# A change to a kernel

A Trainium2 kernel in raw Bass. Each change is traced through the code before it is run; then its result is given, and at the end why.

## The inputs

From the reference program:

~~~python
D_MODEL = 1024
BATCH = 1
SEQ = 512
DEPTH = 1
N_META = 16
POOL_WIDTH = D_MODEL // 2
POOL_WINDOWS = (2, 4, 8, 16)
POOL_GROUP = POOL_WIDTH // len(POOL_WINDOWS)
N_HEADS = 8
HEAD_DIM = 64
ATTN_WIDTH = N_HEADS * HEAD_DIM
Q_BLOCK = 128
RMS_EPS = 1e-6
IN_SIZES = (POOL_WIDTH, POOL_WIDTH, ATTN_WIDTH, ATTN_WIDTH, ATTN_WIDTH, ATTN_WIDTH, N_HEADS, D_MODEL, D_MODEL)
N_IN = 2 * POOL_WIDTH + 4 * ATTN_WIDTH + N_HEADS + 2 * D_MODEL
N_HEADS_2 = D_MODEL // HEAD_DIM
N_SB_HEADS = N_HEADS_2 // 2
N_CA_HEADS = N_HEADS_2 - N_SB_HEADS
D_SB = N_SB_HEADS * HEAD_DIM
D_CA = N_CA_HEADS * HEAD_DIM
D_IN = 3 * D_SB + 3 * D_CA
D_FF = 4 * D_MODEL
CHUNK = 64
LEFT_CHUNKS = 8
BAND = (LEFT_CHUNKS + 1) * CHUNK
REL_CLIP = 128
N_REL = 2 * REL_CLIP + 1
EPS = 1e-6
NEG_INF = -1e30
_drawn_inputs = setup_inputs
def setup_inputs(seed=0):
    out = dict(first_inputs(seed))
    for name, value in second_inputs(seed + 1).items():
        if name != "x":
            out[name + "_2"] = value
    return out
def setup_inputs(seed=0):
    import zlib
    import numpy as np
    out = dict(_drawn_inputs(seed))
    spreads = {}
    factors = {'meta_tokens': 3.465,
     'norm_g': 6.23,
     'final_norm_g': 2.872,
     'g_norm1_2': 8.0,
     'g_q_2': 8.0,
     'g_k_2': 8.0,
     'rel_bias_2': 8.0,
     'g_norm2_2': 8.0,
     'b_ada_2': 3.408}
    for name, (base, spread) in spreads.items():
        noise = np.random.default_rng([zlib.crc32(name.encode()), seed]).standard_normal(out[name].shape)
        drawn = base * np.exp(spread * noise) if base else spread * noise
        out[name] = __import__('jax').numpy.asarray(drawn.astype(out[name].dtype))
    for name, factor in factors.items():
        out[name] = (out[name] * factor).astype(out[name].dtype)
    return out
~~~

## The kernel

This version passes the check below. Parts that the changes do not touch are left out, as marked.

~~~python
from contextlib import ExitStack
import concourse.bass as bass
from concourse import mybir
F32 = mybir.dt.float32
F32R = mybir.dt.float32r
ALU = mybir.AluOpType
ACT = mybir.ActivationFunctionType
AX = mybir.AxisListType
D = 1024
SEQ = 512
META = 16
TOK = META + SEQ
# ... lines 13 to 28 left out
        for kh in range(2):
# ... lines 30 to 37 left out
        for kh in (1, 0):
# ... lines 39 to 46 left out
FG, CA, SB = range(8), range(8, 16), range(16, 24)
LAST_J = {h: -1 if h in FG else 0 for h in range(24)}
def n_score(h, i):
    return 4 * h + 4 - i
# ... lines 51 to 66 left out
AGE = dict(logits=1, max=2, exp=3, rcp=4, norm=5, sig=1, scan=3, weight=4, ph=1, pl=2, half=1, both=2, oh=3, ol=4,
# ... lines 68 to 72 left out
        for _ in range(n):
# ... lines 74 to 76 left out
def program(nc, x, xcols, wall, wf, poolw, params, fng, wada, crow_in, rel, out):
# ... lines 78 to 84 left out
    W_VCA, W_CA, W_VSB, W_SB, W_O, W_MLP = 28, 30, 34, 36, 40, 44
# ... lines 86 to 95 left out
    before = {W_OUT + 3: ("up", 16), W_VCA: ("up", 16), W_VCA + 1: over[W_OUT + 1], W_CA: over[W_OUT + 2],
              W_CA + 1: over[W_VCA + 1], W_MLP: ("value", n_turn(23, 0)), W_MLP + 2: over[W_O + 2]}
    for w_ in range(NH, NW):
        before.setdefault(w_, over[w_ - NH])
    with ExitStack() as ctx:
        def sb(name, shape, dt=F32, where=ctx):
            return where.enter_context(nc.sbuf_tensor(name, shape, dt))
        psum = ctx.enter_context(nc.psum_tensor("psum", [128, 8, 512], F32))
        bank = [psum[:, i, :] for i in range(8)]
# ... lines 105 to 129 left out
        mod = sb("mod", [128, 48])
# ... lines 131 to 134 left out
        c_ng, c_ps, c_g1, c_g2, c_gqk, c_bf, c_bada = (prm[:, 0:8], prm[:, 8:12], prm[:, 12:20], prm[:, 20:28],
# ... lines 136 to 163 left out
        x1 = sb("x1", [128, 4, D], where=w1)
# ... lines 165 to 167 left out
        ml = sb("ml", [128, 8, SEQ], F32R, where=w1a)
# ... lines 169 to 174 left out
        qk = sb("qk", [128, 2, 2, SEQ], where=b2a)
# ... lines 176 to 187 left out
        sq = two
        w2 = ExitStack()
        x2 = sb("x1b", [128, 4, D], where=w2)
        xn2 = sb("xnb", [128, 2, D], where=w2)
# ... lines 192 to 197 left out
        d = sems("dma_", "q0", "q1", "w0", "w1", "w2", "small", "wf", "pw", "c", "cb0", "cb1", "wa0", "wa1", "wa2", "wa3",
                 "crow",
                 "x0", "x1", "x2", "x3", "gf", "g0", "g1", "gt0", "gt1", "x4", "x5", "x6", "x7", "bt0", "bt1", "kd0", "kd1", "out")
        t = sems("pe_", "half", "ss0", "rb", "zh", "v", "f", "tpc", "za", "qz", "ku", "y", "g", "up", "out", "tp1",
                 "vca", "pq", "ss", "vsb", "o", "tp2", "w1", "w2", "score", "turn", "value")
        a = sems("act_", "wh", "sq0", "hh0", "rb", "hn", "wfh", "v", "f", "crow", "za", "qh", "kh", "z", "u", "zs", "yh", "g", "mh",
# ... lines 204 to 210 stand in the diff
            if w in (W_OUT + 3, W_VCA):
                i = 4 * (w - W_OUT - 3)
                return tuple(y[:, i:i + 4, :].rearrange("p a b -> p (a b)") for y in (ah, al))
            if w == W_MLP:
                return wx[:, 0, :], wx[:, 1, :]
            return wh[:, w % NH, :], wl[:, w % NH, :]
# ... lines 217 to 219 left out
        f_qk = {p: m for m, (kind, p) in enumerate(ORDER_1) if kind == "qk"}
        beats_f, first_f = beats_of(pieces_of(FG), [0] * 16 + [1] * 112 + [1, 2] * 16,
                                    lambda x: 0 if x is None else 16 * (f_qk[x[1] // 2] + 1) + 7)
        steps_s = 188
        beats_s, first_s = beats_of(
            pieces_of(CA) + pieces_of(SB), [1, 1, 1, 1, 2] * 22 + [1, 1] + [1, 2] * 24 + [2] * 7 + [4] * 5 + [1] * 16,
# ... lines 226 to 228 left out
        for x_ in beats_f + beats_s:
            if x_ and x_[0] == "T":
                n_ = n_turn(x_[1], x_[2])
                bk_ = (3, 6)[n_ % 2]
                turn_bank[n_] = (bk_, had[bk_])
                had[bk_] = n_
# ... lines 235 to 248 left out
        def off(h, i):
            m = META if h in FG else 0
            return sum(m + 128 * (j + 1) for j in range(i))
        PT = {0: 0, 1: 512, 2: 896, 3: 1152, -1: 1280}
        def head(h):
            if h in FG:
# ... lines 255 to 257 left out
        def block_p(h, i):
            m = META if h in FG else 0
            o = off(h, i)
            return head(h)[0][:, o:o + m + 128 * (i + 1)]
        def score_bank(h, i):
            return (4, 5, 4)[i] if h in FG else (5, 4, 5, 4)[i]
        def scores_at(h, i):
            m, n = META if h in FG else 0, 128 * (i + 1)
# ... lines 266 to 268 left out
        def small(h, i):
            c = 56 + 4 * (n_score(h, i) % 16)
            return sm[:, c:c + 1], sm[:, c + 1:c + 2], sm[:, c + 2:c + 3]
        def n_sb(h, i):
            return n_score(h, i) - 64
# ... lines 274 to 278 left out
            uppers[w_], lowers[w_] = {0: (0,), 1: (1,), 2: (2,), 3: (3,)}, {1: (0,), 2: (1,), 4: (2,), 5: (3,)}
        uppers[W_VSB + 1], lowers[W_VSB + 1] = {4: (0,), 5: (1,), 6: (2,), 7: (3,)}, {5: (0,), 6: (1,), 7: (2, 3)}
        uppers[W_O + 1], lowers[W_O + 1] = {3: (0,), 4: (1,), 5: (2,), 6: (3,)}, {4: (0,), 5: (1,), 6: (2,), 7: (3,)}
        def upper_at(w, s_):
            return uppers.get(w, UPPER).get(s_, ()) if w + 1 < NW else ()
        def lower_at(w, s_):
# ... lines 285 to 291 stand in the diff
                for part_ in range(2):
                    n_ = 16 * p_ + 8 * sub_ + part_
# ... lines 294 to 300 stand in the diff
                return n - 184, 2
            m = (n - 160) % 12
            i, kt = (m // 4, 4 + m % 4) if m < 8 else ((m - 8) // 2, (m - 8) % 2)
            return 2 * ((n - 160) // 12) + i, kt
        def out_bank(h):
            return bank[2 if h in SB and h % 2 else 7]
# ... lines 307 to 329 left out
        def _(e):
# ... lines 331 to 344 left out
            def row_of_c(h):
                if h > 1:
                    e.wait_ge(v["score"], n_score(h - 2, 0))
                e.dma_start(cb[:, h % 2, :], crows[h:h + 1, :].to_broadcast([128, TOK])).then_inc(d[f"cb{h % 2}"], 16)
            def twice(p):
                _, _, *keys = stacks(p)
                for i, k in enumerate(keys):
                    if i < 2:
                        e.wait_ge(a["kh"], 2 * p + i + 1)
                    else:
                        e.wait_ge(v["kl"], 2 * p + i - 1)
# ... lines 356 to 371 left out
            for i in range(4):
                e.dma_start(x1[:, i, :], x[128 * i:128 * i + 128, :]).then_inc(d[f"x{i}"], 16)
            e.dma_start(gf[:, :], fng.to_broadcast([128, D])).then_inc(d["gf"], 16)
            loads_to(W_OUT + 3 + NR)
            for i in range(4):
                e.wait_ge(a["xk"], i + 1)
                e.dma_start(kept[i], x1[:, i, :]).then_inc(d[f"x{4 + i}"], 16)
            def table(h):
                if h > 9:
                    e.wait_ge(v["score"], n_score(h - 2, 0))
# ... lines 382 to 398 left out
            for i in range(4):
                e.wait_ge(d[f"x{4 + i}"], 32)
                e.dma_start(x2[:, i, :], kept[i]).then_inc(d[f"x{i}"], 16)
            loads_to(len(units))
        @block.scalar
        def _(e):
# ... lines 405 to 417 left out
            def first_unit(c, n, done):
                part = slice(512 * c, 512 * (c + n))
                e.dma_start(raw[:, 0, part], wall[0][:, part]).then_inc(d[done], 16)
            def h_raw(kt):
                e.wait_ge(d[f"x{kt}"], 16)
                if kt == 0:
                    e.wait_ge(d["small"], 16)
                e.activation(hh[:, kt, 0:TOK], xt[:, kt, :], ACT.Copy, scale=c_ng[:, kt:kt + 1]).then_inc(a["hh0"], 1)
# ... lines 426 to 429 left out
            def h_first(kt):
# ... lines 431 to 435 left out
                e.activation(hh[:, kt, 0:TOK], xt[:, kt, :], ACT.Copy, scale=c_ng[:, kt:kt + 1]).then_inc(a["hn"], 1)
            def values(i):
# ... lines 438 to 441 left out
                e.activation(v2[0:r, i, :, 0:64], bank[i if i < 4 else 7][0:r, :].rearrange("p (h c) -> p h c", h=8),
                             ACT.Copy, scale=sm[0:r, 48 + i:49 + i]).then_inc(a["v"], 1)
            e.dma_start(prm[:, :], params).then_inc(d["small"], 16)
# ... lines 445 to 481 left out
            e.activation(fe[:, :], fe[:, :], ACT.Exp, scale=-1.0).then_inc(a["f"], 1)
            e.wait_ge(a["f"], 2)
            e.activation(fe[:, :], fe[:, :], ACT.Ln, bias=1.0).then_inc(a["f"], 1)
# ... lines 485 to 498 left out
            def queries(p, src, scale, parts=(0, 1)):
                upper = stacks(p)
                if p > 1 and 0 in parts:
                    e.wait_ge(t["score"], 8 * p - 8)
                for i in parts:
                    e.activation(upper[i][64 * i:64 * i + 64, :], src[64 * i:64 * i + 64, :], ACT.Copy,
                                 scale=scale).then_inc(a["qh"], 1)
            def keys(p, src, parts=(0, 1)):
                _, _, *upper = stacks(p)
                for i in parts:
                    dst = upper[i][64 * i:64 * i + 64, :]
                    if p < 4:
                        dst = dst.rearrange("p (a b) -> p a b", a=2)
# ... lines 512 to 519 stand in the diff
                e.activation(block_p(h, i), block_p(h, i), ACT.Copy, scale=mx).then_inc(a["norm"], 1)
            def sigmoids(h, i):
                n = 128 * (i + 1)
                gg = gb[n_score(h, i) % 2]
                e.wait_ge(t["score"], n_score(h, i))
                e.wait_ge(t["turn"], n_turn(h - 2, 0))
                e.activation(block_p(h, i), scores_at(h, i), ACT.Sigmoid).then_inc(a["sig"], 1)
# ... lines 527 to 530 left out
                e.activation(gg[:, 512 - n:512], scores_at(h, i), ACT.Sigmoid, scale=-1.0).then_inc(a["sig1"], 1)
            def turned(h, j):
                _, ph, _, _, _ = head(h)
                rows, w_ = (128 if j >= 0 else META), 512 - 128 * max(j, 0)
                bk, _ = turn_bank[n_turn(h, j)]
                e.wait_ge(t["turn"], n_turn(h, j))
                if h == 8:
                    e.wait_ge(v["xn1"], 4)
                elif h > 0:
# ... lines 540 to 546 left out
            def out_upper(h):
                y = head(h)[4]
                if h in FG:
                    e.wait_ge(v["oz"], h // 2 + 1)
                else:
                    e.wait_ge(v["o"], h + 1)
                    e.wait_ge(t["vca"], 4)
                e.activation(ah[:, y, :], tmp[:, 1, :], ACT.Copy).then_inc(a["oh"], 1)
            def beat(flat, b_):
                def at(age):
                    return flat[b_ - age] if b_ >= age else None
                if (x_ := at(AGE["norm"])) and x_[0] == "S" and x_[1] not in SB:
                    normalize(*x_[1:])
                if ends(x_ := at(AGE["oh_fg"])) and x_[1] in FG and x_[1] % 2:
                    out_upper(x_[1])
                if ends(x_ := at(AGE["oh"])) and x_[1] not in FG and x_[1] % 2:
                    out_upper(x_[1])
                if (x_ := at(AGE["exp"])) and x_[0] == "S" and x_[1] not in SB:
                    exp(*x_[1:])
                if (x_ := at(AGE["sig"])) and x_[0] == "S" and x_[1] in SB:
                    sigmoids(*x_[1:])
                if (x_ := at(AGE["ph"])) and x_[0] == "T":
                    turned(*x_[1:])
                if ends(x_ := at(AGE["half"])):
                    half_out(x_[1])
            def pool_gate(p, part):
                if part == 0:
                    e.wait_ge(v["y"], p + 1)
                    e.activation(z_raw[p], z_raw[p], ACT.Sigmoid).then_inc(a["zs"], 1)
                else:
                    e.wait_ge(v["yz"], p + 1)
                    e.wait_ge(t["score"], n_score(7, 0))
# ... lines 579 to 648 left out
            def squares(i, part):
                n = 2 * i + part
                if part == 0:
                    e.wait_ge(v["x1"], 4 + i + 1)
                else:
                    e.wait_ge(v["yk"], i + 1)
                e.wait_ge(a["n1"], n) if n else e.wait_ge(v["tile"], 40)
                e.activation(products, scaled[:, i % 2, :] if part else x1[:, i, :], ACT.Square, scale=1.0 / 32,
                             accum_out=sm[:, 120 + n:121 + n]).then_inc(a["n1"], 1)
            def keep(i):
                e.wait_ge(g["rs1"], 3 * i + 3)
                e.activation(x1[:, i, :], scaled[:, i % 2, :], ACT.Copy, scale=sm[:, 128 + 2 * i:129 + 2 * i]).then_inc(a["xk"], 1)
            def h_upper(i, b):
                e.wait_ge(v["t1"], 2 * i + b + 1)
# ... lines 663 to 666 left out
            def vca(i):
                e.wait_ge(t["vca"], i + 1)
                e.activation(v_ca[:, i, :, 0:64], bank[VCA_BANK[i]].rearrange("p (h c) -> p h c", h=8),
                             ACT.Copy).then_inc(a["vca"], 1)
# ... lines 671 to 693 left out
            vca(0)
# ... lines 695 to 697 left out
            vca(1)
            h_upper(3, 0)
            h_upper(3, 1)
            upper(W_CA, 2)
            vca(2)
            upper(W_CA, 3)
            vca(3)
            e.preload_act_table_set("natural_log_exp_and_others")
# ... lines 706 to 722 stand in the diff
                        e.wait_ge(v["qn"], 2 * p - 7)
# ... lines 724 to 730 stand in the diff
                for b_ in range(first_s[n], first_s[n + 1]):
                    beat(beats_s, b_)
                if n < 64 and k % 8 == 7:
# ... lines 734 to 740 stand in the diff
                elif n in VSB_OUT:
                    i = VSB_OUT.index(n)
                    e.wait_ge(t["vsb"], i + 1)
                    if i == 0:
                        e.wait_ge(v["kl"], 16)
                    e.activation(v_sb[:, i, :, 0:64], bank[VSB_BANK[i]].rearrange("p (h c) -> p h c", h=8),
                                 ACT.Copy).then_inc(a["vsb"], 1)
                if 96 <= n < 176 and n - 96 in SB_UPPER:
                    for p, sub, part in SB_UPPER[n - 96]:
                        e.wait_ge(t["pq"], 8 + 2 * p + sub + 1)
                        if sub:
                            keys(8 + p, bank[0], (part,))
                        else:
                            if p == 1:
                                e.wait_ge(t["value"], n_turn(15, 0))
                            queries(8 + p, bank[1], 0.125, (part,))
            for b_ in range(first_s[steps_s], end_s):
                beat(beats_s, b_)
            def squares_2(ch, i):
                n = 4 * ch + i
                e.wait_ge(v["x2"], 2 * n + 2)
                e.wait_ge(a["n3"], n) if n else e.wait_ge(t["value"], n_turn(23, 0))
                e.activation(junk_2, x2[:, i, 512 * ch:512 * ch + 512], ACT.Square, scale=1.0 / 32,
                             accum_out=sm[:, 136 + n:137 + n]).then_inc(a["n3"], 1)
            def h_upper_2(i, b):
                e.wait_ge(v["t2"], 2 * i + b + 1)
# ... lines 767 to 794 left out
            def relu_sq(n):
# ... lines 796 to 798 left out
                else:
                    e.wait_ge(v["hl2"], 8)
# ... lines 801 to 806 left out
            for q in range(4):
# ... lines 808 to 821 left out
                for m in range(4):
                    w = W_MLP + 8 * q + 4 + m
                    for s_ in range(8):
                        slot(w, s_)
                        if q == 3 and m % 2 and s_ % 2:
                            ch, i = m // 2, s_ // 2
                            e.wait_ge(v["x3"], 2 * (24 + 4 * ch + i) + 2)
                            e.dma_start(out[128 * i:128 * i + 128, 512 * ch:512 * ch + 512],
                                        x2[:, i, 512 * ch:512 * ch + 512]).then_inc(d["out"], 16)
            e.wait_ge(d["out"], 16 * 8)
        @block.vector
        def _(e):
# ... lines 834 to 838 left out
            def sum_up(m):
# ... lines 840 to 842 left out
                if m == 40:
                    e.wait_ge(t["score"], n_score(23, 0))
                e.tensor_tensor_reduce(out=products, in0=src, in1=crow, scale=1.0, scalar=0.0, op0=ALU.mult,
                                       op1=ALU.add, accum_out=sm[:, m:m + 1]).then_inc(v["tile"], 1)
                if m in (23, 39, 47):
                    lo = {23: 0, 39: 24, 47: 40}[m]
                    e.wait_ge(v["tile"], m + 1)
                    e.tensor_tensor(mod[:, lo:m + 1], sm[:, lo:m + 1], c_bada[:, lo:m + 1], ALU.add).then_inc(v["mod"], 1)
                if m in (23, 39):
                    s_ = m // 24
                    e.wait_ge(v["mod"], s_ + 1)
                    e.scalar_tensor_tensor(cols[:, s_, :], mod[:, 24 * s_ + 8:24 * s_ + 16], 1.0, (c_g1, c_g2)[s_],
                                           ALU.add, ALU.mult).then_inc(v["ada"], 1)
# ... lines 856 to 860 left out
            def h_lower_raw(kt):
                e.wait_ge(a["hh0"], kt + 1)
                e.scalar_tensor_tensor(hl[:, kt, 0:TOK], xt[:, kt, :], c_ng[:, kt:kt + 1], hh[:, kt, 0:TOK].bitcast(F32),
                                       ALU.mult, ALU.subtract).then_inc(v["hl0"], 1)
            def normed_first(kt):
                e.wait_ge(a["rb"], 1)
                e.tensor_tensor(xt[:, kt, :], xt[:, kt, :], rs[:, :], ALU.mult).then_inc(v["xn0"], 1)
            def h_lower_first(kt):
                e.wait_ge(a["hn"], kt + 1)
                e.scalar_tensor_tensor(hl[:, kt, 0:TOK], xt[:, kt, :], c_ng[:, kt:kt + 1], hh[:, kt, 0:TOK].bitcast(F32),
                                       ALU.mult, ALU.subtract).then_inc(v["hn"], 1)
# ... lines 872 to 878 left out
            def add_squares(kt):
# ... lines 880 to 882 left out
                e.tensor_tensor(acc[:, :], sqs[:, 0, :] if kt == 1 else acc[:, :], sqs[:, kt % 2, :],
                                ALU.add).then_inc(v["acc"], 1)
# ... lines 885 to 902 left out
            e.tensor_scalar(sm[0:META, 52:53], bank[4][0:META, 8:9], 1.0 / D, EPS, ALU.mult,
                            ALU.add).then_inc(v["ss0"], 1)
            e.wait_ge(g["rs0"], 2)
            for i in range(4):
                e.tensor_scalar(dg[:, i, :], ident[:, :], sm[:, 48 + i:49 + i], None, ALU.mult).then_inc(v["dg"], 1)
            e.tensor_scalar(dg[0:META, 4, 0:META], ident[0:META, 0:META], sm[0:META, 52:53], None,
                            ALU.mult).then_inc(v["dg"], 1)
# ... lines 910 to 918 left out
            e.tensor_tensor(fa[:, 0:META], bank[6][:, 0:META], rs[:, 0:META], ALU.mult).then_inc(v["f"], 1)
            e.tensor_tensor(fa[:, META:TOK], bank[5], rs[:, META:TOK], ALU.mult).then_inc(v["f"], 1)
            e.wait_ge(v["f"], 2)
            e.tensor_scalar(fa[:, :], fa[:, :], c_bf, None, ALU.add).then_inc(v["f"], 1)
# ... lines 923 to 927 left out
            e.tensor_tensor_scan(fc[:, :], ones[:, 0:1].to_broadcast([128, TOK]), fa[:, :], 0.0, ALU.mult, ALU.add).then_inc(v["scan"], 1)
            def gate(n):
                e.wait_ge(t["za"], n + 1)
                e.tensor_tensor(za[:, n, :], bank[n % 2], rs[:, META:TOK], ALU.mult).then_inc(v["za"], 1)
            def silu(n):
                e.wait_ge(a["za"], n + 1)
                e.tensor_tensor(za[:, n, :], tmp[:, n % 2, :], za[:, n, :], ALU.mult).then_inc(v["za"], 1)
# ... lines 935 to 956 left out
            def queries(p, src, scale, parts=(0, 1)):
                both = stacks(p)
                for i in parts:
                    rows, other = slice(64 * i, 64 * i + 64), slice(64 - 64 * i, 128 - 64 * i)
                    e.wait_ge(a["qh"], 2 * p + i + 1)
                    e.scalar_tensor_tensor(both[i][other, :], src[rows, :], scale, both[i][rows, :].bitcast(F32),
                                           ALU.mult, ALU.subtract).then_inc(v["ql"], 1)
            def keys(p, src, parts=(0, 1)):
                _, _, *both = stacks(p)
                for i in parts:
                    rows = slice(64 * i, 64 * i + 64)
                    dst, upper_ = both[2 + i][rows, :], both[i][rows, :].bitcast(F32)
                    if p < 4:
                        dst, upper_ = (x_.rearrange("p (a b) -> p a b", a=2) for x_ in (dst, upper_))
                    e.wait_ge(a["kh"], 2 * p + i + 1)
# ... lines 972 to 978 stand in the diff
                        e.wait_ge(d[f"cb{h % 2}"], 16 * (h // 2 + 1))
                        if h > 1:
                            e.wait_ge(t["turn"], n_turn(h - 2, -1))
                        elif h == 0:
                            e.wait_ge(v["cc"], 1)
                            e.wait_ge(t["f"], 2)
                    e.scalar_tensor_tensor(block_p(h, i), scores_at(h, i), ccol[:, i, h:h + 1],
                                           cb[:, h % 2, 0:META + n], ALU.add, ALU.subtract).then_inc(v["score"], 1)
                else:
                    if i == 3:
                        e.wait_ge(g["bt"], h - 7)
# ... lines 990 to 1005 stand in the diff
                e.reciprocal(mx, su).then_inc(v["rcp"], 1)
            def sticks(h, i):
                n = 128 * (i + 1)
                gg = gb[n_score(h, i) % 2][:, 512 - n:512]
                e.wait_ge(g["mask1"], 2 * n_sb(h, i))
                e.tensor_tensor_scan(gg[:, ::-1], gg[:, ::-1], ones[:, 0:1].to_broadcast([128, n]), 1.0, ALU.mult,
                                     ALU.mult).then_inc(v["scan_s"], 1)
            def stick_weights(h, i):
# ... lines 1014 to 1017 left out
                e.tensor_tensor(block_p(h, i), block_p(h, i), gb[n_score(h, i) % 2][:, 513 - n:513],
                                ALU.mult).then_inc(v["pw"], 1)
            def turned(h, j):
                _, ph, pl, _, _ = head(h)
                rows, w_ = (128 if j >= 0 else META), 512 - 128 * max(j, 0)
                bk, _ = turn_bank[n_turn(h, j)]
# ... lines 1024 to 1027 left out
            def both_out(h):
# ... lines 1029 to 1032 left out
                e.tensor_tensor(tmp[par:par + 64, 1, :], out_bank(h)[0:64, :], tmp[0:64, 0, :],
                                ALU.add).then_inc(v["o"], 1)
            def out_gate(h):
                e.wait_ge(v["o"], h + 1)
                e.tensor_tensor(tmp[:, 1, :], tmp[:, 1, :], za[:, h // 2, :], ALU.mult).then_inc(v["oz"], 1)
# ... lines 1038 to 1042 left out
            def beat(flat, b_):
                def at(age):
                    return flat[b_ - age] if b_ >= age else None
                if ends(x_ := at(AGE["ol_fg"])) and x_[1] in FG and x_[1] % 2:
                    out_lower(x_[1])
                if ends(x_ := at(AGE["ol"])) and x_[1] not in FG and x_[1] % 2:
                    out_lower(x_[1])
                if (x_ := at(AGE["weight"])) and x_[0] == "S" and x_[1] in SB:
                    stick_weights(*x_[1:])
                if (x_ := at(AGE["rcp"])) and x_[0] == "S" and x_[1] not in SB:
                    inverse_sum(*x_[1:])
                if (x_ := at(AGE["scan"])) and x_[0] == "S" and x_[1] in SB:
# ... lines 1055 to 1061 stand in the diff
                if ends(x_ := at(AGE["both"])):
                    both_out(x_[1])
                if (x_ := at(AGE["logits"])) and x_[0] == "S" and x_[1] not in SB:
                    logits(*x_[1:])
            def pool_sums(p, s_):
                n = p * (p + 3) // 2
# ... lines 1068 to 1075 left out
                if s_ <= p:
                    e.tensor_tensor(us[s_ % 2][:, lo:TOK], src[:, lo:TOK], src[:, lo - dd:TOK - dd],
                                    ALU.add).then_inc(v["u"], 1)
                else:
                    e.scalar_tensor_tensor(us[(p + 1) % 2][:, META:TOK], us[p % 2][:, META:TOK], 1.0 / (2 << p),
                                           ub[:, META:TOK], ALU.mult, ALU.subtract).then_inc(v["u"], 1)
            def pool_out(p):
                e.wait_ge(t["y"], p + 1)
                e.scalar_tensor_tensor(y_raw[p], bank[2 if p == 3 else 0], c_ps[:, p:p + 1], z_raw[p], ALU.mult,
                                       ALU.mult).then_inc(v["y"], 1)
            def pool_gate(p, part):
                if part == 0:
                    e.wait_ge(a["zs"], p + 1)
                    e.tensor_tensor(y_raw[p], y_raw[p], z_raw[p], ALU.mult).then_inc(v["yz"], 1)
# ... lines 1090 to 1092 left out
            for n in range(steps_f):
# ... lines 1094 to 1096 left out
                if k == 9 and n < 128 and ORDER_1[n // 16][0] == "qk":
                    queries(ORDER_1[n // 16][1], bank[0], 0.125)
                if k == 1 and 16 <= n < 144 and ORDER_1[n // 16 - 1][0] == "qk":
# ... lines 1100 to 1116 left out
            e.tensor_tensor(crow, crow, products, ALU.mult).then_inc(v["crow"], 1)
            def merge(ee, i):
# ... lines 1119 to 1121 left out
                if i % 2 == 0:
                    if n:
                        e.wait_ge(a["mh"], n)
                        e.wait_ge(v["ml"], n)
                    else:
                        e.wait_ge(v["yl"], 4)
                e.tensor_tensor(two[:, i % 2, :], bank[up_bank(ee, i)], sg[:, i, :], ALU.mult).then_inc(v["m"], 1)
                if i % 2:
                    e.wait_ge(v["m"], 3 * n + 2)
                    e.tensor_tensor(two[:, 0, :], two[:, 0, :], two[:, 1, :], ALU.add).then_inc(v["m"], 1)
            def merge_lower(n):
                e.wait_ge(a["mh"], n + 1)
                e.tensor_tensor(ml[:, n, :], two[:, 0, :], mh[:, n, :].bitcast(F32), ALU.subtract).then_inc(v["ml"], 1)
# ... lines 1135 to 1148 left out
            def residual_1(ch, i):
# ... lines 1150 to 1153 left out
                e.tensor_tensor(o, bank[OUT_BANK[ch][i]], o, ALU.add).then_inc(v["x1"], 1)
# ... lines 1155 to 1162 left out
            def scale(i):
                if i > 1:
                    e.wait_ge(a["xk"], i - 1)
                    e.wait_ge(v["xn1"], i - 1)
# ... lines 1167 to 1169 left out
                e.wait_ge(v["x1"], 4 + i + 1)
                e.tensor_tensor(scaled[:, i % 2, :], x1[:, i, :], gf[:, :], ALU.mult).then_inc(v["yk"], 1)
            def norms(i):
                e.wait_ge(g["rs1"], 3 * i + 3)
                e.wait_ge(t["tp1"], i) if i else e.wait_ge(v["ol"], 4)
                e.tensor_scalar(normed, scaled[:, i % 2, :], sm[:, 129 + 2 * i:130 + 2 * i], None,
                                ALU.mult).then_inc(v["xn1"], 1)
            def h_mod(i, b):
                e.wait_ge(t["tp1"], i + 1)
                if i:
                    e.wait_ge(v["hl1"], 2 * i + b - 1)
                elif b == 0:
                    e.wait_ge(v["ada"], 1)
                    e.wait_ge(v["ml"], 8)
                for k in range(4):
                    kt = 4 * b + k
                    ins = e.tensor_scalar(two[:, b, 128 * k:128 * k + 128], bank[TURN_BANK[i % 2][b]][:, 128 * k:128 * k + 128],
                                          cols[:, 0, kt:kt + 1], mod[:, kt:kt + 1], ALU.mult, ALU.add)
                ins.then_inc(v["t1"], 1)
            def h_lower(i, b):
                e.wait_ge(a["hh1"], 2 * i + b + 1)
                part = (slice(None), slice(4 * b, 4 * b + 4), slice(META + 128 * i, META + 128 * i + 128))
                e.tensor_tensor(hl[part], two[:, b, :].rearrange("p (k c) -> p k c", k=4), hh[part].bitcast(F32),
                                ALU.subtract).then_inc(v["hl1"], 1)
            def vca(i):
                e.wait_ge(a["vca"], i + 1)
                e.tensor_tensor(v_ca[:, i, :, 64:128], bank[VCA_BANK[i]].rearrange("p (h c) -> p h c", h=8),
                                v_ca[:, i, :, 0:64].bitcast(F32), ALU.subtract).then_inc(v["vca"], 1)
# ... lines 1198 to 1200 left out
            scale(0)
# ... lines 1202 to 1205 left out
            scale(1)
# ... lines 1207 to 1209 left out
            scale(2)
# ... lines 1211 to 1216 left out
            scale(3)
# ... lines 1218 to 1224 left out
            vca(0)
# ... lines 1226 to 1230 left out
            vca(1)
# ... lines 1232 to 1234 left out
            h_lower(3, 1)
            lower(W_CA, 2)
            vca(2)
            lower(W_CA, 3)
            vca(3)
            for n in range(steps_s):
# ... lines 1241 to 1256 stand in the diff
                    if sub:
                        keys(8 + p, bank[0], (part,))
                    else:
# ... lines 1260 to 1277 stand in the diff
                                    v_sb[:, i, :, 0:64].bitcast(F32), ALU.subtract).then_inc(v["vsb"], 1)
            for b_ in range(first_s[steps_s], end_s):
                beat(beats_s, b_)
            def add_gated(j, bk, ready, n, ch, i, sem):
                o = x2[:, i, 512 * ch:512 * ch + 512]
                dst = tmp[:, n % 2, :]
# ... lines 1284 to 1287 left out
                elif n == 0:
# ... lines 1289 to 1293 left out
                e.tensor_tensor(dst, bank[bk], gt[:, j, 512 * ch:512 * ch + 512], ALU.mult).then_inc(sem, 1)
                e.wait_ge(sem, 2 * n + 1)
                e.tensor_tensor(o, o, dst, ALU.add).then_inc(sem, 1)
            def norm_2(i):
# ... lines 1298 to 1300 left out
                e.tensor_scalar(xn2[:, i % 2, :], x2[:, i, :], sm[:, 144 + i:145 + i], None,
                                ALU.mult).then_inc(v["xn2"], 1)
            def h_mod_2(i, b):
                e.wait_ge(t["tp2"], i + 1)
                if i:
                    e.wait_ge(v["hl2"], 2 * i + b - 1)
                elif b == 0:
                    e.wait_ge(v["ada"], 2)
                    e.wait_ge(v["qn"], 8)
                for k in range(4):
                    kt = 4 * b + k
                    ins = e.tensor_scalar(two[:, b, 128 * k:128 * k + 128],
                                          bank[TURN_BANK_2[i % 2][b]][:, 128 * k:128 * k + 128],
                                          cols[:, 1, kt:kt + 1], mod[:, 24 + kt:25 + kt], ALU.mult, ALU.add)
                ins.then_inc(v["t2"], 1)
            def h_lower_2(i, b):
                e.wait_ge(a["hh2"], 2 * i + b + 1)
                part = (slice(None), slice(4 * b, 4 * b + 4), slice(META + 128 * i, META + 128 * i + 128))
                e.tensor_tensor(hl[part], two[:, b, :].rearrange("p (k c) -> p k c", k=4), hh[part].bitcast(F32),
                                ALU.subtract).then_inc(v["hl2"], 1)
            def out_sum(ch, i):
                add_gated(0, W_O_BANK[ch][i], t["o"], 4 * ch + i, ch, i, v["x2"])
# ... lines 1323 to 1362 left out
            def square(n):
# ... lines 1364 to 1366 left out
                else:
                    e.wait_ge(v["score"], 64)
                e.scalar_tensor_tensor(s2[n % 2], bank[w1_bank(n)], 0.0, two[:, n % 2, :], ALU.max,
                                       ALU.mult).then_inc(v["r2"], 1)
# ... lines 1371 to 1397 left out
        def _(e):
# ... lines 1399 to 1413 left out
            def mask_fg(h, i):
                p = block_p(h, i)
                n = p.shape[1]
                e.wait_ge(v["score"], n_score(h, i))
                e.affine_select(out=p[:, n - 128:n], in_=p[:, n - 128:n], compare_op=ALU.is_ge, fill=NEG, base=0,
                                pattern=[[-1, 128]], channel_multiplier=1).then_inc(g["mask"], 1)
# ... lines 1420 to 1428 left out
            def gate_rows(s_):
                e.wait_ge(v["mod"], 2 * s_ + 1)
# ... lines 1431 to 1447 left out
            def load_tile(m):
                if m in range(4, 40) or m > 43:
                    e.wait_ge(v["tile"], m - 3)
                dst, loaded, _ = tile_of(m)
# ... lines 1452 to 1454 left out
            for i in range(4):
# ... lines 1456 to 1458 left out
                e.tensor_scalar(r[:, 0:1], m1, EPS, None, ALU.add).then_inc(g["rs1"], 1)
                e.wait_ge(a["n1"], 2 * i + 2)
                e.wait_ge(g["rs1"], 3 * i + 1)
                e.tensor_scalar(r[:, 1:2], r[:, 0:1], EPS, m2, ALU.mult, ALU.add).then_inc(g["rs1"], 1)
# ... lines 1463 to 1489 left out
        def _(e):
# ... lines 1491 to 1576 left out
            def score(h, i):
# ... lines 1578 to 1625 left out
            def value(h, j):
                _, ph, pl, vals, _ = head(h)
                i0, rows, w_ = max(j, 0), (128 if j >= 0 else META), 512 - 128 * max(j, 0)
                lhs = vals[0:rows, j if j >= 0 else 4, :]
                if j == 3:
                    if h == 0:
                        e.wait_ge(v["v"], 5)
                    elif h == 8:
                        e.wait_ge(v["vca"], 4)
                    elif h == 16:
                        e.wait_ge(v["vsb"], 4)
                    if h == 17:
                        e.wait_ge(v["vsb"], 3)
# ... lines 1639 to 1650 left out
            def product(p):
# ... lines 1652 to 1656 left out
                else:
                    m = [kind for kind in ORDER_1].index(("uz", p)) + 1
                    e.wait_ge(*((a["z"], ORDER_1[m][1] + 1) if ORDER_1[m][0] == "uz" else (v["ql"], 2 * ORDER_1[m][1] + 2)))
                e.matmul(bank[2 if p == 3 else 0], pw[:, 128 * p:128 * p + 128], us[(p + 1) % 2][:, META:TOK],
                         start=True, stop=True).then_inc(t["y"], 1)
            for m in range(8):
                w = W_1 + m
                for k in range(16):
                    n = 16 * m + k
                    if k == 0:
# ... lines 1667 to 1671 left out
                        else:
                            e.wait_ge(v["ql"], 2 * ORDER_1[m - 1][1] + 2)
                        if m > 1 and ORDER_1[m - 2][0] == "uz":
                            e.wait_ge(v["y"], ORDER_1[m - 2][1] + 1)
                    if k == 8:
# ... lines 1677 to 1681 left out
                        else:
                            e.wait_ge(v["kl"], 2 * ORDER_1[m - 1][1] + 2)
# ... lines 1684 to 1745 left out
            for kh in range(2):
                w = W_OUT + kh
                for i in range(4):
                    if kh == 0 and i == 0:
                        e.wait_ge(v["m"], 22)
                    if kh == 0 and i == 3:
                        e.wait_ge(v["turn"], n_turn(7, -1))
                    for k in range(4):
                        if i == 0:
                            e.wait_ge(v["wl"], 4 * w + k + 1)
                            e.wait_ge(v["ml"], 4 * kh + k + 1)
                        ins = by_rows(w, k, 4 * kh + k, bank[OUT_BANK[0][i]], (mh, ml), 128 * i, 128,
                                      kh == 0 and k == 0, kh == 1 and k == 3)
                    if kh:
                        ins.then_inc(t["out"], 1)
                if kh == 0:
                    ins.then_inc(t["half"], 1)
            def out_block(i):
                if i == 0:
                    e.wait_ge(v["m"], 24)
                for kt in range(8):
# ... lines 1767 to 1769 left out
                    ins = by_rows(w, kt % 4, kt, bank[OUT_BANK[1][i]], (mh, ml), 128 * i, 128, kt == 0, kt == 7)
                ins.then_inc(t["out"], 1)
            def turn_block(i):
                e.wait_ge(v["xn1"], i + 1)
                if i < 2:
                    e.wait_ge(v["x1"], 2 * i + 2)
                else:
                    e.wait_ge(v["t1"], 2 * i - 2)
# ... lines 1778 to 1781 left out
            def vca_block(i):
                for kt in range(8):
# ... lines 1784 to 1786 left out
                    if kt % 4 == 0:
                        e.wait_ge(v["hl1"], 2 * i + kt // 4 + 1)
                    ins = by_rows(w, kt % 4, kt, bank[VCA_BANK[i]], (hh, hl), META + 128 * i, 128, kt == 0, kt == 7)
                ins.then_inc(t["vca"], 1)
# ... lines 1791 to 1799 left out
            turn_block(3)
            vca_block(2)
            vca_block(3)
            for n in range(steps_s):
                w, k = W_CA + n // 16, n % 16
                if n < 64:
# ... lines 1806 to 1813 stand in the diff
                    if k % 8 == 7:
                        ins.then_inc(t["pq"], 1)
                elif n < 96:
# ... lines 1817 to 1823 stand in the diff
                    if i == 3 and kt == 3:
                        ins.then_inc(t["half"], 1)
                    if kt == 7:
                        ins.then_inc(t["vsb"], 1)
                elif n < 160:
                    p, sub = (n - 96) // 16, k // 8
                    if k % 8 == 0:
                        if p:
                            e.wait_ge(v["kl"] if sub else v["ql"], 16 + 2 * p)
                        else:
                            e.wait_ge(v["vsb"], 4 if sub else 2)
# ... lines 1835 to 1837 left out
                else:
                    i, kt = o_step(n)
                    w = W_O + (kt < 4)
                    if kt == 4:
                        e.wait_ge(*((v["ql"], 24), (v["kl"], 24), (a["sig1"], 32), (a["sig1"], 32))[i])
                    if i == 0:
                        e.wait_ge(v["wl"], 4 * w + kt % 4 + 1)
                        e.wait_ge(v["ol"], 8 if kt > 3 else 9 + kt)
# ... lines 1846 to 1853 stand in the diff
                    else:
                        e.wait_ge(v["vca"], 3)
                    e.matmul(bank[2], blk[:, :], sq[:, sub, :], start=True, stop=True).then_inc(t["ss"], 1)
                for b_ in range(first_s[n], first_s[n + 1]):
                    beat(beats_s[b_])
            for b_ in range(first_s[steps_s], end_s):
# ... lines 1860 to 1864 left out
            def turn_2(i):
                e.wait_ge(v["xn2"], i + 1)
                if i > 1:
                    e.wait_ge(v["t2"], 2 * i - 2)
                for kt in range(8):
                    ins = e.transpose(bank[TURN_BANK_2[i % 2][kt // 4]][:, 128 * (kt % 4):128 * (kt % 4) + 128],
                                      xn2[:, i % 2, 128 * kt:128 * kt + 128], ident[:, :])
# ... lines 1872 to 1891 left out
            def hidden(sub, c0, n):
                for k in range(8):
                    if c0 == 0 and sub == 1 and k == 2:
                        turn_2(3)
                    if c0 == 0 and k % 4 == 0:
                        e.wait_ge(v["hl2"], 5 + k // 4)
                    elif k % 4 == 0:
                        e.wait_ge(v["hl2"], 7 + k // 4)
# ... lines 1900 to 1906 left out
            for q in range(4):
# ... lines 1908 to 1918 left out
                for m in range(4):
                    w, ch, kh = W_MLP + 8 * q + 4 + m, m // 2, m % 2
                    for i in range(4):
                        for k in range(4):
                            if i == 0:
                                e.wait_ge(v["wl"], 4 * w + k + 1)
                                if ch == 0:
                                    e.wait_ge(v["sl"], 8 * q + 4 * kh + k + 1)
# ... lines 1927 to 1979 left out
~~~

## The check

Each version is built for the chip and then run in the instruction-level simulator with its race detector on. The run must end, and the outputs must be finite and agree with the reference within bounds. A version can fail by a data race, a semaphore race, a deadlock, NaN or inf, wrong values, a read of memory that it has not written, or a refusal by the build. The simulator fills memory that was never written with NaN and refuses most reads of bytes that still belong to an earlier tile.

## Change 1, to the kernel above

~~~diff
--- before.py
+++ after.py
@@ -204,7 +204,7 @@
                  "n1", "xk", "hh1", "vca", "sq", "ln", "sq_s", "vsb", "n3", "hh2", "r", "sh",
                  "exp", "norm", "sig", "sig1", "turn", "o", "oh")
         v = sems("dve_", "wl", "acc", "ss0", "dg", "xn0", "hl0", "hn", "wfl", "v", "f", "scan", "crow", "cc", "za", "u", "y", "yz", "yl", "m",
-                 "ml", "tile", "mod", "ada", "x1", "yk", "xn1", "t1", "hl1", "vca", "q", "qn", "ql", "kl", "vsb", "x2", "xn2", "t2", "hl2",
+                 "ml", "tile", "mod", "ada", "x1", "yk", "xn1", "t1", "hl1", "vca", "qn", "ql", "kl", "vsb", "x2", "xn2", "t2", "hl2",
                  "r2", "sl", "x3", "score", "max", "rcp", "scan_s", "pw", "turn", "o", "oz", "ol")
         g = sems("pool_", "const", "rs0", "rs1", "rs3", "mask", "mask1", "bt", "gb")
         def home(w):
@@ -285,7 +285,9 @@
             return lowers.get(w, LOWER).get(s_, ()) if w + 1 < NW else ()
         def vsb_step(n):
             m = n - 64
-            return (m % 2, m // 2) if m < 16 else (2 + m // 4 % 2, m % 4 + 4 * ((m - 16) // 8))
+            return 2 * (m // 16) + m // 4 % 2, m % 4 + 4 * (m % 16 // 8)
+        SQUARES = {8 * n_ + 7: (n_ // 2, n_ % 2) for n_ in range(8)}
+        LAG_SUM, LAG_ROOT, LAG_NORM = 2, 3, 4
         SB_UPPER, SB_LOWER = {}, {}
         for p_ in range(4):
             for sub_ in range(2):
@@ -294,7 +296,7 @@
                     SB_UPPER.setdefault(n_ + 7, []).append((p_, sub_, part_))
                     SB_LOWER.setdefault(n_ + (9 if p_ == 3 and sub_ else 10), []).append((p_, sub_, part_))
         TURN_BANK_2 = ((1, 0), (4, 5))
-        VSB_OUT = (79, 80, 91, 95)
+        VSB_OUT = (78, 79, 91, 95)
         VSB_BANK, W_O_BANK = (0, 1, 2, 0), ((1, 0, 4, 5), (2, 3, 6, 7))
         def o_step(n):
             if n >= 184:
@@ -512,8 +514,12 @@
                     e.activation(dst, src[64 * i:64 * i + 64], ACT.Copy).then_inc(a["kh"], 1)
             def exp(h, i):
                 mx, su, nmx = small(h, i)
-                e.wait_ge(v["max"], n_score(h, i))
-                e.activation(block_p(h, i), block_p(h, i), ACT.Exp, bias=nmx, accum_out=su).then_inc(a["exp"], 1)
+                if h in FG:
+                    e.wait_ge(v["max"], n_score(h, i))
+                else:
+                    e.wait_ge(v["score"], n_score(h, i))
+                e.activation(block_p(h, i), block_p(h, i), ACT.Exp, bias=nmx, scale=1.0 if h in FG else -1.0,
+                             accum_out=su).then_inc(a["exp"], 1)
             def normalize(h, i):
                 mx, su, nmx = small(h, i)
                 e.wait_ge(v["rcp"], n_score(h, i))
@@ -706,17 +712,14 @@
             def inverse(p, sub):
                 e.wait_ge(t["ss"], 2 * p + sub + 1)
                 e.activation(sq[:, sub, :], bank[2], ACT.Ln, scale=1.0 / 64, bias=eps[:, :]).then_inc(a["ln"], 1)
+                e.wait_ge(a["ln"], 2 * p + sub + 1)
+                e.activation(sq[:, sub, :], sq[:, sub, :], ACT.Exp, scale=-0.5).then_inc(a["sq_s"], 1)
             for n in range(steps_s):
                 w, k = W_CA + n // 16, n % 16
                 if k % 2:
                     slot(w, k // 2)
-                if 16 <= n < 80:
-                    if k == 2:
-                        inverse(n // 16 - 1, 0)
-                    if k == 4:
-                        inverse(n // 16 - 1, 1)
-                        e.wait_ge(a["ln"], 2 * (n // 16))
-                        e.activation(sq[:, :, :], sq[:, :, :], ACT.Exp, scale=-0.5).then_inc(a["sq_s"], 1)
+                if n - LAG_ROOT in SQUARES:
+                    inverse(*SQUARES[n - LAG_ROOT])
                 if 16 <= n < 80 and k in (6, 8, 10, 12):
                     p, part = 3 + n // 16, (k // 2 - 3) % 2
                     if k < 10:
@@ -724,7 +727,7 @@
                         if k == 6 and p == 4:
                             e.wait_ge(v["yk"], 4)
                             e.wait_ge(v["xn1"], 4)
-                        queries(p, qk[:, p % 2, 0, :], 1.0, (part,))
+                        queries(p, qk[:, p % 2, 0, :], 0.125, (part,))
                     else:
                         e.wait_ge(v["qn"], 2 * p - 6)
                         keys(p, qk[:, p % 2, 1, :], (part,))
@@ -734,7 +737,7 @@
                     p, sub = n // 16, k // 8
                     e.wait_ge(t["pq"], 2 * p + sub + 1)
                     if p:
-                        e.wait_ge(v["qn"], 2 * p)
+                        e.wait_ge(v["qn"], 2 * p + sub - 1)
                     else:
                         e.wait_ge(v["hl1"], 8)
                     e.activation(sq[:, sub, :], bank[sub], ACT.Square).then_inc(a["sq"], 1)
@@ -972,7 +975,7 @@
                     e.tensor_tensor(dst, src[rows], upper_, ALU.subtract).then_inc(v["kl"], 1)
             def logits(h, i):
                 n = 128 * (i + 1)
-                mx, _, _ = small(h, i)
+                _, _, nmx = small(h, i)
                 e.wait_ge(t["score"], n_score(h, i))
                 if h in FG:
                     if i == 3:
@@ -990,16 +993,12 @@
                         if h > 9:
                             e.wait_ge(t["turn"], n_turn(h - 2, 0))
                     e.tensor_tensor_reduce(out=block_p(h, i), in0=scores_at(h, i), in1=bt[h % 2][:, 512 - n:512],
-                                           scale=1.0, scalar=-3.0e38, op0=ALU.add, op1=ALU.max,
-                                           accum_out=mx).then_inc(v["score"], 1)
+                                           scale=-1.0, scalar=3.0e38, op0=ALU.add, op1=ALU.min,
+                                           accum_out=nmx).then_inc(v["score"], 1)
             def maximum(h, i):
-                mx, _, nmx = small(h, i)
-                if h in FG:
-                    e.wait_ge(g["mask"], n_score(h, i))
-                    e.tensor_reduce(nmx, block_p(h, i), AX.X, ALU.max, negate=True).then_inc(v["max"], 1)
-                else:
-                    e.wait_ge(v["score"], n_score(h, i))
-                    e.tensor_scalar(nmx, mx, -1.0, None, ALU.mult).then_inc(v["max"], 1)
+                _, _, nmx = small(h, i)
+                e.wait_ge(g["mask"], n_score(h, i))
+                e.tensor_reduce(nmx, block_p(h, i), AX.X, ALU.max, negate=True).then_inc(v["max"], 1)
             def inverse_sum(h, i):
                 mx, su, _ = small(h, i)
                 e.wait_ge(a["exp"], n_score(h, i))
@@ -1055,7 +1054,7 @@
                     sticks(*x_[1:])
                 if ends(x_ := at(AGE["gate"])) and x_[1] in FG and x_[1] % 2:
                     out_gate(x_[1])
-                if (x_ := at(AGE["max"])) and x_[0] == "S" and x_[1] not in SB:
+                if (x_ := at(AGE["max"])) and x_[0] == "S" and x_[1] in FG:
                     maximum(*x_[1:])
                 if (x_ := at(AGE["pl"])) and x_[0] == "T":
                     turned(*x_[1:])
@@ -1241,16 +1240,21 @@
                 w, k = W_CA + n // 16, n % 16
                 if k % 2:
                     slot(w, k // 2)
-                if 16 <= n < 80 and k in (5, 6):
-                    p, sub = n // 16 - 1, k - 5
-                    e.wait_ge(a["sq_s"], p + 1)
-                    e.wait_ge(v["q"], 2 * p + sub + 1)
-                    e.tensor_tensor(qk[:, p % 2, sub, :], qk[:, p % 2, sub, :], sq[:, sub, :],
-                                    ALU.mult).then_inc(v["qn"], 1)
+                if n - LAG_NORM in SQUARES:
+                    p, sub = SQUARES[n - LAG_NORM]
+                    e.wait_ge(a["sq_s"], 2 * p + sub + 1)
+                    if sub == 0 and p == 0:
+                        for j in range(4):
+                            e.wait_ge(d[f"x{4 + j}"], 32)
+                    if sub == 0 and p > 1:
+                        e.wait_ge(a["kh"], 2 * p + 6)
+                        e.wait_ge(v["kl"], 2 * p + 6)
+                    e.scalar_tensor_tensor(qk[:, p % 2, sub, :], bank[sub], c_gqk[:, sub:sub + 1], sq[:, sub, :],
+                                           ALU.mult, ALU.mult).then_inc(v["qn"], 1)
                 if 16 <= n < 80 and k in (7, 9, 11, 13):
                     p, part = 3 + n // 16, (k // 2 - 3) % 2
                     if k < 10:
-                        queries(p, qk[:, p % 2, 0, :], 1.0, (part,))
+                        queries(p, qk[:, p % 2, 0, :], 0.125, (part,))
                     else:
                         keys(p, qk[:, p % 2, 1, :], (part,))
                 for p, sub, part in SB_LOWER.get(n - 96, ()):
@@ -1260,18 +1264,7 @@
                         queries(8 + p, bank[1], 0.125, (part,))
                 for b_ in range(first_s[n], first_s[n + 1]):
                     beat(beats_s, b_)
-                if n < 64 and k % 8 == 7:
-                    p, sub = n // 16, k // 8
-                    e.wait_ge(a["sq"], 2 * p + sub + 1)
-                    if sub == 0 and p == 0:
-                        for j in range(4):
-                            e.wait_ge(d[f"x{4 + j}"], 32)
-                    if sub == 0 and p > 1:
-                        e.wait_ge(a["kh"], 2 * p + 6)
-                        e.wait_ge(v["kl"], 2 * p + 6)
-                    e.tensor_scalar(qk[:, p % 2, sub, :], bank[sub], c_gqk[:, sub:sub + 1], (0.125, 1.0)[sub],
-                                    ALU.mult, ALU.mult).then_inc(v["q"], 1)
-                elif n in VSB_OUT:
+                if n in VSB_OUT:
                     i = VSB_OUT.index(n)
                     e.wait_ge(a["vsb"], i + 1)
                     e.tensor_tensor(v_sb[:, i, :, 64:128], bank[VSB_BANK[i]].rearrange("p (h c) -> p h c", h=8),
@@ -1806,8 +1799,7 @@
                     p, sub = n // 16, k // 8
                     if k % 8 == 0:
                         if p:
-                            e.wait_ge(v["q"], 2 * p + sub - 1)
-                            e.wait_ge(a["sq"], 2 * p + sub - 1)
+                            e.wait_ge(v["qn"], 2 * p + sub - 1)
                         else:
                             e.wait_ge(v["vca"], sub + 1)
                     ins = by_cols(w, sub, k % 8, bank[sub], META, SEQ, k % 8 == 0, k % 8 == 7, sub == 0)
@@ -1817,7 +1809,7 @@
                     i, kt = vsb_step(n)
                     w = W_VSB + kt // 4
                     if kt == 0:
-                        e.wait_ge(*((v["q"], 7), (v["q"], 8), (a["ln"], 8), (v["vsb"], 1))[i])
+                        e.wait_ge(*((v["qn"], 7), (v["qn"], 8), (a["ln"], 8), (v["vsb"], 1))[i])
                     if i == 0:
                         e.wait_ge(v["wl"], 4 * w + kt % 4 + 1)
                     ins = by_rows(w, kt % 4, kt, bank[VSB_BANK[i]], (hh, hl), META + 128 * i, 128, kt == 0, kt == 7)
@@ -1846,8 +1838,8 @@
                     ins = by_rows(w, kt % 4, kt, bank[W_O_BANK[0][i]], (ah, al), 128 * i, 128, kt == 4, False)
                     if i == 3 and kt == 7:
                         ins.then_inc(t["half"], 1)
-                if 16 <= n < 80 and k in (1, 3):
-                    p, sub = n // 16 - 1, k // 2
+                if n - LAG_SUM in SQUARES:
+                    p, sub = SQUARES[n - LAG_SUM]
                     e.wait_ge(a["sq"], 2 * p + sub + 1)
                     if p or sub:
                         e.wait_ge(a["ln"], 2 * p + sub)
~~~

### Trace

1. The hunks, in order.
 - The DVE semaphore list loses "q".
 - `vsb_step` gets a new order for n = 64..79. `SQUARES` and lags 2, 3, 4 are added. `VSB_OUT` goes from (79, 80, 91, 95) to (78, 79, 91, 95).
 - ACT `exp`: CA heads wait on v["score"] and use scale -1.
 - ACT `inverse`: Ln and Exp per half, at lag 3. Pair queries use scale 0.125. The square waits on qn at 2p+sub-1.
 - DVE `logits` writes the negated logits and a min into nmx. `maximum` runs for FG only, at its call in `beat` too.
 - DVE norm: one `scalar_tensor_tensor` from bank[sub] into qk at lag 4. The step-7 scaling into qk is removed with its waits.
 - PE: block start and vsb waits move to qn. Sums into bank 2 run at lag 2.

2. The name "q". Printed uses of v["q"] stood in DVE norms, DVE scaling, PE block start and PE vsb start, and all four are replaced. Lines left out cannot be checked for more.

3. CA softmax arithmetic. `scale=-1.0, scalar=3.0e38, op0=ALU.add, op1=ALU.min` gives block = -(s+b) and nmx = min of that = -max, the scale acting on the op0 result. The Trainium skill does not say where this instruction applies its scale; that reading is the only open point. `exp` then computes exp(-1·block + nmx) = exp(l - max), as the skill's ScalarE page states func(scale·in+bias). A large negative masked logit becomes large positive, loses the min and gives exp = 0. The result matches the old one.

4. Does exp still see nmx in time, and are counts sound? `n_score` is 4h+4-i, so h = 8, i = 3 gives 33, and logits increments v["score"] once per score. FG maximum counts 1..32 in v["max"], and the FG exp wait asks for at most 32. CA no longer waits on max. The printed lines hold no other v["max"] wait.

5. Ring of 16 columns for nmx. logits(n) overwrites nmx read by exp(n-16). DVE ran `inverse_sum` for n-16 earlier, which waits for a["exp"] at n-16. That closes it. mx is now written only by the reciprocal of score n, after waiting exp n; ACT issued normalize n-16 before that exp, and the skill calls the ACT queue strict FIFO.

6. Square pipeline, first trip. `SQUARES` = {7:(0,0), 15:(0,1), 23:(1,0), … 63:(3,1)}. Block 0 finishes in bank 0 at PE step 7 (pq=1), and ACT squares it into sq[0] at step 7 (sq=1). PE at step 9 sums into bank 2 after sq≥1 and v["vca"]≥3, giving ss=1. ACT at step 10 takes Ln (ln=1), waits for it, then Exp (sq_s=1). DVE at step 11 waits sq_s≥1, then the four x4..x7 waits, and writes qk[:,0,0,:], qn=1. Every dependency between engines points to an earlier step, except that ACT's square waits for PE's matmul of the same step.

7. Bank 2 is now written at step 9 instead of 17. Could a vca reader still hold it? The first sum waits vca≥3, while blocks on banks 0 and 1 wait vca≥1 and ≥2. `VCA_BANK` is left out; this numbering fits bank 2 as the third entry, but the fourth entry is not printed. The first sum's own sq wait puts ACT's vca(3) ahead of it, leaving only DVE's fourth read unordered if that entry were 2, which nothing shows.

8. Bank reuse, middle trip. Block b = 2 (n = 16) writes bank 0 after qn≥2·1+0-1 = 1, the norm of block 0 at DVE step 11. That norm waited for sq_s, which follows ln, ss and sq, so ACT's square read is covered by the removed a["sq"] wait's successor. Block 3 at n = 24 needs qn≥2, made at step 19.

9. Reuse of sq[sub]. ACT squares block 2 at step 23 after qn≥1, so the reader of sq[0] has finished; PE's read was finished before Ln overwrote it (t["ss"]). The next bank 2 sum waits a["ln"]≥2p+sub, so the previous Ln read is done.

10. qk slots and scale. norm(2,0) at step 43 waits kh≥10 and kl≥10. Pair 4 keys run at ACT 26, 28 and DVE 27, 29, giving count 10. norm(3,0) at 59 needs 12, from pair 5 at 42..45. Pair 4 queries at ACT 22 ask qn≥1 (made at 11); keys at 26 ask qn≥2 (made at 19). Pair 7 queries at 70 need qn≥7 (59), keys at 74 need qn≥8 (67). The factor 0.125 left the norm, and appears in both ACT and DVE queries, so upper minus lower agree. It is a power of two.

11. New norm operands. in0 is PSUM, in1 is SBUF `sq`, the scalar is a [128,1] SBUF column. That is one PSUM tensor input, within the skill's PSUM rule for VectorE. sq was already read by DVE.

12. `vsb_step`. m = 0..3 gives (0, 0..3); 4..7 gives (1, 0..3); 8..11 gives (0, 4..7); 12..15 gives (1, 4..7); 16..31 gives i = 2, 3 as before. All 32 pairs occur once, each with kt ascending. n = 64 waits qn≥7 (DVE 59). n = 68 waits qn≥8: PE sum at 65, ACT 66, DVE 67. No cycle. i = 2 in bank 2 waits ln≥8 (ACT 66).

13. t["vsb"] rises at n = 75, 79, 91, 95. ACT at 78 waits 1 and kl≥16; kl 16 comes from DVE step 77. ACT at 79 waits 2. i = 3 reuses bank 0 at n = 84 after vsb≥1, from DVE 78. Bank 1's first reuse at 96 asks vsb≥2.

14. Does the earlier weight use deadlock? i = 0, kt = 7 now falls at n = 75 rather than 78, needing the fourth lower piece of W_VSB+1. The printed dict {1:(0,), 2:(1,), 4:(2,), 5:(3,)} places it at slot 5, n = 64+11 = 75, before DVE's beats of that step. kt = 6 at n = 74 needs slot 4, DVE 73. Both hold if that dict serves W_VSB; the loop header is left out. A later slot would be a cycle, which no printed line shows.

15. Forecast. The riskiest new access is PE's early start of kt = 7 at n = 75, closed by the slot-5 lower entry as printed. The next is bank 2 at step 9, held by vca≥3. Banks, sq, qk and small columns are each closed by a count, and the arithmetic agrees. The version should pass.

Verdict before the run: it passes the check (chance of passing: 81 in 100).

### Result

The version passed the check.

## Why change 1 passed

A near version deadlocked:

~~~text
DeadlockException: Deadlock detected!
simulate(): machine quiescent with 33 timeline(s) still parked — deadlock:
  core 0 I-1309: parked on SemWait { wait: SyncWait { sync_type: semaphore, id: 151, ant_name: Some("pe_ss"), wait_mode: sem_ge_imm, wait_value: Some(8), wait_reg: None }, receive_overhead_ns: 8 }
  core 0 I-230: parked on SemWait { wait: SyncWait { sync_type: semaphore, id: 171, ant_name: Some("act_kh"), wait_mode: sem_ge_imm, wait_value: Some(15), wait_reg: None }, receive_overhead_ns: 0 }
[cut]
~~~

From that version to this one:

~~~diff
--- before.py
+++ after.py
@@ -286,5 +286,5 @@
         def vsb_step(n):
             m = n - 64
-            return (m % 2, m // 2) if m < 16 else (2 + m // 4 % 2, m % 4 + 4 * ((m - 16) // 8))
+            return 2 * (m // 16) + m // 4 % 2, m % 4 + 4 * (m % 16 // 8)
         SQUARES = {8 * n_ + 7: (n_ // 2, n_ % 2) for n_ in range(8)}
         LAG_SUM, LAG_ROOT, LAG_NORM = 2, 3, 4
@@ -297,5 +297,5 @@
                     SB_LOWER.setdefault(n_ + (9 if p_ == 3 and sub_ else 10), []).append((p_, sub_, part_))
         TURN_BANK_2 = ((1, 0), (4, 5))
-        VSB_OUT = (79, 80, 91, 95)
+        VSB_OUT = (78, 79, 91, 95)
         VSB_BANK, W_O_BANK = (0, 1, 2, 0), ((1, 0, 4, 5), (2, 3, 6, 7))
         def o_step(n):
~~~

The easiest place to break is the start of the second V block. PE's wait for it is now `(v["qn"], 8)`. The eighth qn increment is DVE's norm of the last square, `SQUARES` key 63, and it sits at the end of a chain: PE's sum into bank 2 at n = 65 (`LAG_SUM` 2), ACT's Ln and Exp at 66, DVE at 67. PE's own program feeds that wait, so the wait must stand after the sum in PE's order.

The new `vsb_step` returns `2 * (m // 16) + m // 4 % 2`, so block 1 with kt = 0 falls at n = 68, three steps after the sum. The near version's `(m % 2, m // 2)` put it at n = 65. There the wait and matmul stand before the `if n - LAG_SUM in SQUARES` sum of the same step, so PE waits for qn 8 before issuing the sum that leads to it.

The message fits: an instruction is parked on `pe_ss` ≥ 8, which is ACT's `inverse(3, 1)` asking `2 * p + sub + 1`. PE's and DVE's own parks are in the cut part. The `act_kh` ≥ 15 park is downstream: pair 7's keys need qn 8 too.

The passing kernel with the old order was safe because its wait was `(v["q"], 8)`, raised by DVE's step-63 scaling, which needed no later PE sum. The rule is from the code: each engine issues its program in order.

On a chip. No chip run of this version is shown, and a pass in the simulator leaves that open.

The trace in hindsight. The forecast was right. Step 12 decided it: "n = 68 waits qn≥8: PE sum at 65, ACT 66, DVE 67. No cycle." That is the very chain the near version broke. Step 15 ranked kt = 7 at n = 75 as the riskiest access; the run showed the kt = 0 wait of block 1 as the place that broke.

The pass settles, for the simulator, step 3's doubt about where `tensor_tensor_reduce` applies its scale, step 7's unprinted fourth `VCA_BANK` entry, and step 14's unprinted loop header for the weight slots. Those three rested on left-out lines or on a reading of the instruction. What a later slot would do, as step 14 supposes, is not run.

To carry over. When a wait moves to a semaphore whose last increment depends on work that the waiting engine itself issues, check where that work stands in the engine's program: inside one step, a wait placed before the lagged matmul is already a cycle.
